# A change to a kernel

A Trainium2 kernel in raw Bass. Each change is traced through the code before it is run; then its result is given, and at the end why.

## The inputs

From the reference program:

~~~python
D_MODEL = 1024
BATCH = 1
SEQ = 512
DEPTH = 2
CHUNK = 64
Q_BLOCK = 128
N_MIXERS = 2
N_MLA_LAYERS = (DEPTH + 1) // 2
N_GDN_LAYERS = DEPTH // 2
MLA_HEADS = D_MODEL // 128
MLA_NOPE = 128
MLA_ROPE = 64
MLA_V = 128
MLA_Q_LORA = 3 * D_MODEL // 8
MLA_KV_LORA = D_MODEL // 4
ROPE_THETA = 10000.0
GDN_HEADS = D_MODEL // 128
GDN_DK = 128
GDN_DV = 128
GDN_CONV = 4
D_FF = 4 * D_MODEL
NORM_EPS = 1e-6
MAX_POS_OFFSET = 65536
kernel_name = 'hybrid_mla_gdn_sandwich_adaln'
~~~

The reference program's inputs, by name, type and shape:

~~~text
x: float32 [1, 512, 1024]
c: float32 [1, 1024]
positions: int32 [1, 512]
ada_w: float32 [2, 1024, 6144]
ada_b: float32 [2, 6144]
sandwich_g: float32 [2, 4, 1024]
mla_w_in: float32 [1, 1024, 704]
mla_q_norm_g: float32 [1, 384]
mla_kv_norm_g: float32 [1, 256]
mla_w_uq: float32 [1, 384, 1536]
mla_w_ukv: float32 [1, 256, 2048]
mla_w_o: float32 [1, 1024, 1024]
gdn_w_in: float32 [1, 1024, 4112]
gdn_conv_w: float32 [1, 4, 3072]
gdn_a_log: float32 [1, 8]
gdn_dt_bias: float32 [1, 8]
gdn_out_norm_g: float32 [1, 128]
gdn_w_o: float32 [1, 1024, 1024]
ffn_w1: float32 [2, 1024, 4096]
ffn_w2: float32 [2, 4096, 1024]
~~~

## The kernel

This version passes the check below. Parts that the changes do not touch are left out, as marked.

~~~python
from contextlib import ExitStack
import numpy as np
import concourse.bass as bass
from concourse import mybir
F32 = mybir.dt.float32
F32R = mybir.dt.float32r
I32 = mybir.dt.int32
ALU = mybir.AluOpType
ACT = mybir.ActivationFunctionType
AX = mybir.AxisListType
P = 128
D = 1024
SEQ = 512
KD = D // P
# ... lines 15 to 21 stand in the diff
NOPE = 128
KQ = Q_LORA // P
# ... lines 24 to 28 left out
QKV_W = 3 * D
ATT_SCALE = float((NOPE + ROPE) ** -0.5)
MASKED = -1e30
# ... lines 32 to 34 left out
V_CONV = V_SW + 64
N_VEC = V_CONV + 96
C_ID, C_TRI, C_MASK = 0, P, 2 * P
C_FREQ = C_MASK + LEVELS * P // 2
C_SIGN, C_EARLY, C_LATE = C_FREQ + 1, C_FREQ + 2, C_FREQ + 2 + P
N_CONST = C_LATE + P
def constants():
    out = np.zeros((P, N_CONST), np.float32)
    j, c = np.arange(P)[:, None], np.arange(P)[None, :]
# ... lines 44 to 50 stand in the diff
    freq = ROPE_THETA ** (-np.arange(half) / half)
    out[:, C_FREQ] = freq[np.arange(P) % half]
    out[:, C_SIGN] = np.where(np.arange(P) % ROPE < half, -1.0, 1.0)
# ... lines 54 to 61 left out
def build(nc, a, out):
# ... lines 63 to 67 left out
    with root:
        sems = {}
        def sem(name):
            if name not in sems:
                sems[name] = root.enter_context(nc.semaphore(name))
            return sems[name]
        def sb(stack, name, shape, dt=F32, side="left"):
            return stack.enter_context(nc.sbuf_tensor(name, shape, dt, side=side))
        bank = [root.enter_context(nc.psum_tensor(f"bank{i}", [P, 512], F32)) for i in range(8)]
# ... lines 77 to 82 left out
        const = sb(root, "const", [P, N_CONST])
# ... lines 84 to 89 left out
        ident = const[:, C_ID:C_ID + P]
        w_loaded = [sem("w_loaded0"), sem("w_loaded1")]
        w_hi_ready, w_lo_ready, tile_done = sem("w_hi_ready"), sem("w_lo_ready"), sem("tile_done")
        def load_weights(sp, n, src, g=0):
            if n >= 2:
                sp.wait_ge(w_lo_ready, n - 1 + 8 * g)
            at = 0
            for part in src if isinstance(src, list) else [src]:
                k, cols = part.shape[1:]
                dst = w_raw[n % 2][:, 0:size[n]].rearrange("p (k n) -> p k n", k=k)[:, :, at:at + cols]
# ... lines 100 to 106 left out
        def rest_weights(dve, n, g=0):
            dve.wait_ge(w_hi_ready, n + 1 + 8 * g)
            dve.tensor_tensor(w_lo[n % 2][:, 0:size[n]], w_raw[n % 2][:, 0:size[n]],
                              w_hi[n % 2][:, 0:size[n]].bitcast(F32), ALU.subtract).then_inc(w_lo_ready, 1)
# ... lines 111 to 119 left out
        def src_of(n):
            if n == N_UQ - 1:
                w, at = rows(a["mla_w_in"][0], KD), 256 * n
# ... lines 123 to 125 left out
            if n < N_UKV:
                w, at = rows(a["mla_w_uq"][0], KQ), 2 * (NOPE + ROPE) * (n - N_UQ)
# ... lines 128 to 135 left out
            if n < N_GWO:
                kind = (n - N_GDN) // 4
                at = 256 * ((n - N_GDN) % 4) + (D, 0, 2 * D, QKV_W + 2 * HEADS)[kind]
# ... lines 139 to 160 left out
        def load_ada(sp, m, g=0):
# ... lines 162 to 356 left out
        rope_t = [sb(low_stack, f"rope_t{i}", [P, SEQ], side="right") for i in range(2)]
# ... lines 358 to 515 left out
                def step(ins, n):
                    ins.then_inc(angle_step, 1)
                    dve.wait_ge(angle_step, n)
# ... lines 519 to 582 left out
        with nc.Block() as block:
# ... lines 584 to 631 left out
            def _(act):
                for n in range(N_UQ, N_WO):
                    round_weights(act, n + 1)
                    for i in range(2 if n < N_UKV else 8):
# ... lines 636 to 640 left out
                        else:
                            dst = v_tok[:, i - 4, 512 * (n - N_UKV):512 * (n - N_UKV + 1)]
# ... lines 643 to 660 left out
        with ExitStack() as st, nc.Block() as block:
# ... lines 662 to 665 left out
            inv_ready, prob_ready, turned, turned_copied = sem("inv_ready"), sem("prob_ready"), sem("turned"), sem("turned_copied")
# ... lines 667 to 763 left out
        def out_projection_parts(name, n0, s_hi, s_lo, ada_at, edge, s_ready=None):
# ... lines 765 to 833 left out
        def mlp(name, l, n0, f_hi, f_lo, with_ada):
# ... lines 835 to 838 left out
            relu = [sb(u_stack, f"{name}_relu{i}", [P, SEQ], side="right") for i in range(2)]
            usq = [sb(u_stack, f"{name}_usq{i}", [P, SEQ], side="right") for i in range(2)]
# ... lines 841 to 851 left out
            with nc.Block() as block:
# ... lines 853 to 927 left out
                def _(dve):
# ... lines 929 to 931 left out
                    def body(g, final):
                        for j in range(8):
# ... lines 934 to 947 left out
                            else:
                                for i in range(2):
# ... lines 950 to 952 left out
                                    dve.tensor_tensor(y[:, t - 8], y[:, t - 8], bank[4 + t % 2][:],
                                                      ALU.add).then_inc(y_added, 1)
# ... lines 955 to 958 left out
                            if not final or (j < 7 and n0 + 24 + j + 2 < N_END):
                                rest_weights(dve, n0 + j + 2, g)
                    groups(dve, body)
# ... lines 962 to 970 stand in the diff
            return v.unsqueeze(1).to_broadcast([P, TT, P])
        def over_cols(v):
            return v.unsqueeze(2).to_broadcast([P, TT, P])
        def halves(v, l, which):
            m = 1 << l
            return v.rearrange("p (b two m) -> p b two m", two=2, m=m)[:, :, which, :]
        def packed(v, l):
            return v.rearrange("p (b m) -> p b m", m=1 << l)
        def gdn(h_hi, h_lo):
            st = ExitStack()
            kt, ke, lt, inv_t, inv = (sb(st, v, [P, HEADS, SEQ]) for v in ("kt", "ke", "lt", "inv_t", "inv"))
            work = sb(st, "work", [P, 4, SEQ])
            state = sb(st, "state", [P, HEADS, P])
            v_conv = sb(st, "v_conv", [P, 2, SEQ])
            (g_, beta, g_cum, e_g, e_end, to_end, key_sq, key_ln, key_inv, g_key, kb_scale, ke_scale, q_eps, o_rms) = (
# ... lines 986 to 997 stand in the diff
            head_in = inv[:, 6, 320:336].rearrange("p (i h) -> p i h", h=HEADS)
            ba_f = inv[0:2 * HEADS, 7, :]
# ... lines 1000 to 1018 stand in the diff
                sem("scan_" + v) for v in ("o", "up", "state", "o_squared", "o_kept", "o_summed", "oz"))
            on_mean, on_root, on_inv, on_rows, on_scaled, on_hi, on_rest = (
                sem("on_" + v) for v in ("mean", "root", "inv", "rows", "scaled", "hi", "rest"))
# ... lines 1022 to 1028 left out
            def conv_dst(T):
                return kt[:, T] if T < FIRST_Q else q[:, T - FIRST_Q] if T < FIRST_V else v_conv[:, T % 2]
            def conv_tap(T, j):
                at = V_CONV + 24 * j + 8 * (1, 0, 2)[T // 8] + T % 8
# ... lines 1033 to 1038 stand in the diff
                    sp.dma_start(w_ba, rows(a["gdn_w_in"][0], KD)[:, :, QKV_W:QKV_W + 2 * HEADS]).then_inc(gate_in, 16)
                    for i, name in enumerate(("gdn_a_log", "gdn_dt_bias")):
                        sp.dma_start(head_in[:, i], a[name].to_broadcast([P, HEADS])).then_inc(gate_in, 16)
                    for n in (n0, n0 + 1):
                        load_weights(sp, n + 2, src_of(n + 2))
                    sp.wait_ge(x_new, 2 * KD)
# ... lines 1045 to 1061 stand in the diff
                    sp.dma_start(x[:].rearrange("p k t -> p (k t)"), x_kept).then_inc(x_back, 16)
                    op_sp(sp, 1)
                @block.tensor
                def _(pe):
                    def project(T, k):
                        if k == 0:
                            pe.wait_ge(w_lo_ready, n0 + T // 2 + 1)
                            if T - 2 >= FIRST_Z:
                                pe.wait_ge(z_done, T - 2 - FIRST_Z + 1)
# ... lines 1071 to 1078 left out
                    def sum_of(T):
                        pe.wait_ge(head_squared, T + 1)
                        if T == GROUP or T == FIRST_Q:
                            pe.wait_ge(norm_dve, 1 if T == GROUP else 5)
                        for t in range(TT):
                            at = 32 * (T // 8) + HEADS * t + T % 8
# ... lines 1085 to 1087 left out
                    def turn_k(h):
                        pe.wait_ge(conv_silu, h + 1)
                        pe.wait_ge(norm_dve, 4 if h < GROUP else 8)
                        pe.wait_ge(gate_step, 14)
                        pe.wait_ge(gate_act, 3)
                        if h:
                            pe.wait_ge(k_used, 2 * h)
                        for t in range(TT):
                            pe.transpose(row_bank[:, P * t:P * t + P], kb_scale[:, t, h:h + 1].to_broadcast([P, P]), ident)
                        for t in range(TT):
                            last = pe.transpose(k_bank[:, P * t:P * t + P], kt[:, h, P * t:P * t + P], ident)
# ... lines 1099 to 1118 stand in the diff
                            pe.wait_ge(v_scaled, h)
                        else:
                            pe.wait_ge(k_used, 2 * HEADS)
# ... lines 1122 to 1164 stand in the diff
                        if t == 1 and g == 0:
                            pe.wait_ge(v_scaled, HEADS)
# ... lines 1167 to 1171 left out
                        last.then_inc(ks_ready, 1)
                    def new_values(t, g):
# ... lines 1174 to 1183 stand in the diff
                            r = work[:, g, P * i:P * i + P] if t else vb[:, h, 0:P]
                            last = pe.matmul(vn_bank[:, P * i:P * i + P], inv_t[:, h, P * t:P * t + P], r, start=True,
                                             stop=True)
                        last.then_inc(vn_ready, 1)
                    def outputs(t, g):
                        pe.wait_ge(vn_copied, 2 * t + g + 1)
# ... lines 1190 to 1196 stand in the diff
                            vn = work[:, 2 + g, P * i:P * i + P]
# ... lines 1198 to 1209 left out
                    def sum_outputs(t, g):
# ... lines 1211 to 1213 left out
                        for i, h in enumerate(heads_of(g)):
                            at = HEADS * t + h
# ... lines 1216 to 1228 left out
                    for T in range(2, SCAN_AT):
                        if 0 <= T - 3 < FIRST_V:
                            sum_of(T - 3)
                        if T == 6:
# ... lines 1233 to 1269 stand in the diff
                                last = pe.transpose(bank[2][:, 16 * t:16 * t + 16], ba_f[:, P * t:P * t + P],
                                                    ident[0:2 * HEADS, 0:2 * HEADS])
                            last.then_inc(gate_pe, 1)
                    def fill(s0, s1):
                        for s in range(s0, s1):
# ... lines 1275 to 1281 stand in the diff
                        if t:
# ... lines 1283 to 1310 left out
                    op_pe(pe)
# ... lines 1312 to 1340 stand in the diff
                        part = slice(0, P * (TT - 1))
                        pool.tensor_tensor(vb[:, h, part], vb[:, h, part], z[:, h, part], ALU.mult).then_inc(oz_ready, 1)
                    op_pool(pool)
                @block.scalar
                def _(act):
# ... lines 1346 to 1352 stand in the diff
                        act.wait_ge(conv_step, 3 * T + 3)
                        act.activation(conv_dst(T), conv_dst(T), ACT.Silu).then_inc(conv_silu, 1)
                    def square(T):
                        act.wait_ge(conv_silu, T + 1)
# ... lines 1357 to 1359 left out
                    def key_norm(g):
                        act.wait_ge(norm_dve, 4 * g + 1)
                        act.activation(group_of(key_ln, g), group_of(key_sq, g), ACT.Ln).then_inc(norm_act, 1)
                        act.wait_ge(norm_act, 2 * g + 1)
# ... lines 1364 to 1378 stand in the diff
                        act.activation(w_ba_hi[:], w_ba, ACT.Copy).then_inc(gate_act, 1)
# ... lines 1380 to 1450 left out
                def _(dve):
                    def step(ins, n):
                        ins.then_inc(gate_step, 1)
                        dve.wait_ge(gate_step, n)
# ... lines 1455 to 1457 left out
                    def convolve(T):
                        dve.wait_ge(conv_first, T + 1)
                        dst, ps = conv_dst(T), bank[T % 2]
                        for j in range(1, CONV):
                            if j > 1:
                                dve.wait_ge(conv_step, 3 * T + j - 1)
                            dve.scalar_tensor_tensor(dst[:, j:], ps[:, 0:SEQ - j], conv_tap(T, CONV - 1 - j), dst[:, j:],
                                                     ALU.mult, ALU.add).then_inc(conv_step, 1)
# ... lines 1466 to 1469 left out
                    def key_scales(g):
                        dve.wait_ge(norm_act, 2 * g + 2)
                        dve.wait_ge(gate_act, 9)
                        dve.scalar_tensor_tensor(group_of(g_key, g), group_of(key_ln, g), 0.5, group_of(g_cum, g),
                                                 ALU.mult, ALU.add).then_inc(norm_dve, 1)
# ... lines 1475 to 1478 left out
                    def scale_keys(h):
# ... lines 1480 to 1482 left out
                        dve.tensor_tensor(kb[:, h], kt[:, h], row_bank[:], ALU.mult).then_inc(k_used, 1)
                        dve.tensor_tensor(tiles4(ke[:, h]), tiles4(k_bank[:]), over_cols(ke_scale[:, :, h]),
                                          ALU.mult).then_inc(k_used, 1)
# ... lines 1486 to 1529 stand in the diff
                            step(dve.tensor_tensor(t_, ba[:, :, HEADS:], bias, ALU.add), 2)
                            step(dve.scalar_tensor_tensor(abs_, t_, -1.0, t_, ALU.mult, ALU.max), 3)
                            step(dve.tensor_scalar(t_, t_, 0.0, None, ALU.max), 4)
                        if T == 5:
                            dve.wait_ge(gate_pe, 3)
# ... lines 1535 to 1559 stand in the diff
                            step(dve.scalar_tensor_tensor(e_, u_, -1.0, e_, ALU.add, ALU.subtract), 6)
# ... lines 1561 to 1576 left out
                        if T == 18:
                            dve.wait_ge(head_summed, FIRST_V)
# ... lines 1579 to 1590 stand in the diff
                        last.then_inc(r_ready, 1)
                    def next_state(t, g):
                        dve.wait_ge(up_ready, 2 * t + g + 1)
                        if t == 0:
                            dve.tensor_copy(state[:, GROUP * g:GROUP * g + GROUP], tiles4(up_bank_[:])).then_inc(state_ready, 1)
# ... lines 1596 to 1610 left out
                    for g in range(2):
                        dve.wait_ge(o_squared, 6 + g + 1)
                        dve.wait_ge(z_done, HEADS)
                        part = (slice(None), slice(GROUP * g, GROUP * g + GROUP), slice(P * (TT - 1), SEQ))
# ... lines 1615 to 1635 left out
        def h_pair(name):
            st = ExitStack()
# ... lines 1638 to 1701 left out
~~~

## The check

Each version is built for the chip and then run in the instruction-level simulator with its race detector on. The run must end, and the outputs must be finite and agree with the reference within bounds. A version can fail by a data race, a semaphore race, a deadlock, NaN or inf, wrong values, a read of memory that it has not written, or a refusal by the build. The simulator fills memory that was never written with NaN and refuses most reads of bytes that still belong to an earlier tile.

## Change 1, to the kernel above

~~~diff
--- before.py
+++ after.py
@@ -15,7 +15,7 @@
 TT = SEQ // P
 HEADS = 8
 CHUNK = 64
-LEVELS = 7
+LEVELS = 3
 Q_LORA = 384
 KV_LORA = 256
 ROPE = 64
@@ -44,7 +44,7 @@
     out[:, C_ID:C_ID + P] = j == c
     out[:, C_TRI:C_TRI + P] = j <= c
     for l in range(LEVELS):
-        m = 1 << l
+        m = 16 << l
         block = np.arange(P // 2)[None, :] // m
         out[:, C_MASK + l * P // 2:C_MASK + (l + 1) * P // 2] = (j // (2 * m) == block) & (j // m % 2 == 1)
     half = ROPE // 2
@@ -962,9 +962,11 @@
             u_stack.close()
         N_TILES = 24
         FIRST_Q, FIRST_V, FIRST_Z = 8, 16, 24
-        UNITS = HEADS // 2
         GROUP = HEADS // 2
-        K_AT, GRAM_AT, V_AT, INV_AT, SCAN_AT = 8, 11, 19, 19, 26
+        K_AT, GRAM_AT, QUERY_AT, V_AT, SCAN_AT = 8, 9, 11, 19, 26
+        GATHER_AT, BLOCK_AT, LEVEL_AT = (12, 16), (14, 18), (18, 22)
+        BLOCK, PITCH = 16, 17 * 16
+        PARKED = (0, 1, 4, 5)
         def tiles4(v):
             return v.rearrange("p (t c) -> p t c", t=TT)
         def over_tiles(v):
@@ -986,12 +988,17 @@
                 sb(st, v, [P, TT, HEADS]) for v in (
                     "g_", "beta", "g_cum", "e_g", "e_end", "to_end", "key_sq", "key_ln", "key_inv", "g_key", "kb_scale",
                     "ke_scale", "q_eps", "o_rms"))
+            y16 = sb(st, "y16", [P, PITCH])
+            small = state[:].rearrange("p h c -> p (h c)")
+            u16, tmp16, t16 = small[:, 0:PITCH], small[:, PITCH:PITCH + 512], small[:, PITCH + 512:PITCH + 576]
             w_ba_hi = sb(st, "w_ba_hi", [P, KD, 2 * HEADS], F32R)
             w_ba_lo = sb(st, "w_ba_lo", [P, KD, 2 * HEADS], F32R)
             kb, q, aq, vb, z = x, y, kt, lt, inv
             o_hi, o_lo = h_hi, h_lo
             x_kept = nc.dram_tensor("x_kept", (P, KD * SEQ), F32, kind="Internal").ap()
             v_kept = nc.dram_tensor("v_kept", (HEADS, P, SEQ), F32, kind="Internal").ap()
+            u_kept = nc.dram_tensor("u_kept", (2, 8, 4 * TT, BLOCK * BLOCK), F32, kind="Internal").ap()
+            y_kept = nc.dram_tensor("y_kept", (2, 2, 8, 4 * TT, BLOCK * BLOCK), F32, kind="Internal").ap()
             hf, xr = [lt[:, i] for i in range(2)], [lt[:, 2 + i] for i in range(2)]
             t_, abs_, e_, u_, ln_ = (inv[:, 6, 32 * i:32 * i + 32].rearrange("p (t h) -> p t h", h=HEADS) for i in range(5))
             ba = inv[:, 6, 256:320].rearrange("p (t h) -> p t h", h=2 * HEADS)
@@ -1000,19 +1007,22 @@
             w_ba = inv[:, 5, 0:KD * 2 * HEADS].rearrange("p (k n) -> p k n", n=2 * HEADS)
             k_bank, row_bank, norm_bank = bank[2], bank[3], bank[7]
             grow_bank, kk_bank, qk_bank = bank[4], bank[5], bank[6]
-            w_bank, step_bank, step_t_bank = bank[4], bank[5], bank[6]
+            w_bank, step_bank, step_t_bank = bank[4], bank[5], bank[3]
             ks_bank, vn_bank, up_bank_, o_bank = bank[2], bank[3], bank[4], (bank[5], bank[6])
             gate_in, gate_step, gate_act, gate_pe = sem("gate_in"), sem("gate_step"), sem("gate_act"), sem("gate_pe")
             conv_first, conv_step, conv_silu = sem("conv_first"), sem("conv_step"), sem("conv_silu")
             head_squared, head_summed = sem("head_squared"), sem("head_summed")
             norm_dve, norm_act = sem("norm_dve"), sem("norm_act")
             k_turned, k_used = sem("k_turned"), sem("k_used")
-            gram, diff, gram_exp, masked, q_decayed, gram_out = (
-                sem("gram_" + v) for v in ("ready", "diff", "exp", "masked", "q_decayed", "out"))
+            gram, diff, gram_exp, masked, q_decayed, lt_ready, qk_ready, aq_ready = (
+                sem("gram_" + v) for v in ("ready", "diff", "exp", "masked", "q_decayed", "lt", "qk", "aq"))
+            blocks_out, blocks_in, back_out, y_init, block_step, block_done = (
+                sem("block_" + v) for v in ("out", "in", "back_out", "init", "step", "done"))
+            blocks_back = [sem(f"block_back{i}") for i in range(2)]
             v_turned_, v_scaled, x_out = (sem("v_" + v) for v in ("tok", "scaled", "x_out"))
             v_out, v_back = ([sem(f"v_{v}{i}") for i in range(2)] for v in ("out", "back"))
-            inv_set, work_zero, w_ready, w_masked, step_ready, stepped = (
-                sem("inv_" + v) for v in ("set", "zero", "w_ready", "w_masked", "step_ready", "stepped"))
+            inv_zero, work_zero, w_ready, w_masked, step_ready, stepped = (
+                sem("inv_" + v) for v in ("zeroed", "work_zero", "w_ready", "w_masked", "step_ready", "stepped"))
             z_done, ks_ready, r_ready, vn_ready, vn_copied = (
                 sem("scan_" + v) for v in ("z_done", "ks", "r", "vn", "vn_copied"))
             o_ready, up_ready, state_ready, o_squared, o_kept, o_summed, oz_ready = (
@@ -1033,6 +1043,13 @@
                 return vec[:, at:at + 1]
             def heads_of(g):
                 return range(GROUP * g, GROUP * g + GROUP)
+            def diagonal(v, g, b):
+                return v[BLOCK * b:BLOCK * b + BLOCK, GROUP * g:GROUP * g + GROUP, :].rearrange(
+                    "p h (t c) -> p (h t) c", c=P)[:, :, BLOCK * b:BLOCK * b + BLOCK]
+            def square_of(v, m, i, j):
+                v = v.rearrange("p (b s) -> p b s", s=2 * m * (BLOCK + 1))
+                at = BLOCK * i + j
+                return v[:, :, at:at + BLOCK * m].rearrange("p b (i w) -> p b i w", w=BLOCK)[:, :, :, 0:m]
             with nc.Block() as block:
                 @block.sync
                 def _(sp):
@@ -1045,17 +1062,40 @@
                     sp.dma_start(x_kept, x[:].rearrange("p k t -> p (k t)")).then_inc(x_out, 16)
                     for T in range(1, 2 * 16 - 2):
                         h = T + 1 - V_AT
-                        if 0 <= h < HEADS - 1:
+                        if h in PARKED:
                             sp.wait_ge(v_scaled, h + 1)
                             sp.dma_start(v_kept[h], v_conv[:, h % 2]).then_inc(v_out[h % 2], 16)
+                        if T in GATHER_AT:
+                            g = GATHER_AT.index(T)
+                            sp.wait_ge(lt_ready, GROUP * g + GROUP)
+                            for b in range(8):
+                                sp.dma_start(u_kept[g, b].rearrange("n (j i) -> j n i", i=BLOCK), diagonal(lt, g, b)).then_inc(
+                                    blocks_out, 16)
+                            sp.wait_ge(blocks_out, 16 * 8 * (g + 1))
+                            if g:
+                                sp.wait_ge(block_done, 2)
+                            sp.dma_start(u16[:, 0:BLOCK * BLOCK], u_kept[g].rearrange("b n s -> (b n) s")).then_inc(blocks_in, 16)
+                        if T in BLOCK_AT:
+                            g = BLOCK_AT.index(T)
+                            for i, v in enumerate((y16, u16)):
+                                sp.wait_ge(block_done, 2 * g + i + 1)
+                                sp.dma_start(y_kept[g, i].rearrange("b n s -> (b n) s"), v[:, 0:BLOCK * BLOCK]).then_inc(
+                                    back_out, 16)
+                            sp.wait_ge(back_out, 32 * (g + 1))
+                            sp.wait_ge(inv_zero, 2 * (g + 1))
+                            for b in range(8):
+                                for i, v in enumerate((inv_t, inv)):
+                                    sp.dma_start(diagonal(v, g, b), y_kept[g, i, b].rearrange("n (j i) -> j n i", i=BLOCK)).then_inc(
+                                        blocks_back[g], 16)
                         if T % 2 and n0 + (T + 3) // 2 < N_GWO:
                             n = n0 + (T + 3) // 2
                             load_weights(sp, n + 2, src_of(n + 2))
-                        if T == 25:
-                            for h in range(HEADS - 1):
-                                sp.wait_ge(w_ready, UNITS * 6 + h // 2 + 1)
-                                sp.wait_ge(v_out[h % 2], 16 * (h // 2 + 1))
-                                sp.dma_start(vb[:, h], v_kept[h]).then_inc(v_back[h // GROUP], 16)
+                        if T in (LEVEL_AT[0] + 3, LEVEL_AT[1] + 3):
+                            g = (T - LEVEL_AT[0]) // 4
+                            for i in range(2):
+                                sp.wait_ge(w_ready, 6 * g + 5)
+                                sp.wait_ge(v_out[i], 16 * (g + 1))
+                                sp.dma_start(vb[:, GROUP * g + i], v_kept[GROUP * g + i]).then_inc(v_back[g], 16)
                     load_weights(sp, N_GWO + 2, src_of(N_GWO + 2))
                     sp.wait_ge(x_out, 16)
                     sp.wait_ge(ks_ready, 6)
@@ -1099,20 +1139,24 @@
                         last.then_inc(k_turned, 1)
                     def gram_of(h):
                         pe.wait_ge(k_used, 2 * h + 1)
-                        pe.wait_ge(conv_silu, FIRST_Q + h + 1)
                         if h:
-                            pe.wait_ge(gram_exp, 2 * h)
-                            pe.wait_ge(gram_out, 2 * h)
+                            pe.wait_ge(gram_exp, 2 * h - 1)
+                            pe.wait_ge(lt_ready, h)
                         for t in range(TT):
                             last = pe.transpose(grow_bank[:, P * t:P * t + P], g_cum[:, t, h:h + 1].to_broadcast([P, P]), ident)
                         last.then_inc(gram, 1)
                         for t in range(TT):
                             tok = slice(P * t, P * t + P)
-                            pe.matmul(kk_bank[:, tok], kt[:, h, tok], kb[:, h, tok], start=True, stop=True)
+                            last = pe.matmul(kk_bank[:, tok], kt[:, h, tok], kb[:, h, tok], start=True, stop=True)
+                        last.then_inc(gram, 1)
+                    def query_of(h):
+                        pe.wait_ge(conv_silu, FIRST_Q + h + 1)
+                        if h:
+                            pe.wait_ge(aq_ready, h)
                         for t in range(TT):
                             tok = slice(P * t, P * t + P)
                             last = pe.matmul(qk_bank[:, tok], kt[:, h, tok], q[:, h, tok], start=True, stop=True)
-                        last.then_inc(gram, 1)
+                        last.then_inc(qk_ready, 1)
                     def turn_v(h):
                         pe.wait_ge(conv_silu, FIRST_V + h + 1)
                         if h:
@@ -1122,43 +1166,44 @@
                         for t in range(TT):
                             last = pe.transpose(k_bank[:, P * t:P * t + P], v_conv[:, h % 2, P * t:P * t + P], ident)
                         last.then_inc(v_turned_, 1)
-                    def off_blocks(l, u):
-                        at = UNITS * l + u
+                    def off_blocks(s, u):
+                        g, l, at = s // 3, 4 + s % 3, 2 * s + u
                         if at:
                             pe.wait_ge(w_masked, at)
                         else:
                             pe.wait_ge(gram_exp, 2 * HEADS)
-                            pe.wait_ge(inv_set, 2 * HEADS)
-                        if l:
-                            pe.wait_ge(stepped, at - UNITS + 1)
+                        if s % 3:
+                            pe.wait_ge(stepped, at - 1)
                         else:
-                            pe.wait_ge(gram_out, 2 * (2 * u + 2))
+                            pe.wait_ge(blocks_back[g], 16 * 16)
                         for i in range(2):
+                            h = GROUP * g + 2 * u + i
                             for t in range(TT):
                                 half = P // 2 * (TT * i + t)
                                 tok = slice(P * t, P * t + P)
-                                last = pe.matmul(packed(w_bank[:, half:half + P // 2], l), lt[:, 2 * u + i, tok],
-                                                 halves(inv[:, 2 * u + i, tok], l, 0), start=True, stop=True)
+                                last = pe.matmul(packed(w_bank[:, half:half + P // 2], l), lt[:, h, tok],
+                                                 halves(inv[:, h, tok], l, 0), start=True, stop=True)
                         last.then_inc(w_ready, 1)
-                    def step_blocks(l, u):
-                        at = UNITS * l + u
+                    def step_blocks(s, u):
+                        g, l, at = s // 3, 4 + s % 3, 2 * s + u
                         pe.wait_ge(w_masked, at + 1)
-                        if u < 2:
-                            pe.wait_ge(work_zero, 2 * l + u + 1)
+                        pe.wait_ge(work_zero, at + 1)
                         if at:
                             pe.wait_ge(stepped, at)
                         else:
-                            pe.wait_ge(gram_out, 2 * HEADS)
+                            pe.wait_ge(lt_ready, HEADS)
+                            pe.wait_ge(k_used, 2 * HEADS)
                         for i in range(2):
+                            h = GROUP * g + 2 * u + i
                             for t in range(TT):
                                 half = P // 2 * (TT * i + t)
                                 tok = slice(P * t, P * t + P)
-                                w = work[:, 2 * (u % 2) + i, tok]
+                                w = work[:, 2 * u + i, tok]
                                 if l < 6:
-                                    pe.matmul(packed(step_bank[:, half:half + P // 2], l), inv_t[:, 2 * u + i, tok],
+                                    pe.matmul(packed(step_bank[:, half:half + P // 2], l), inv_t[:, h, tok],
                                               halves(w, l, 0), start=True, stop=True)
                                 last = pe.matmul(packed(step_t_bank[:, half:half + P // 2], l), w,
-                                                 halves(inv_t[:, 2 * u + i, tok], l, 1), start=True, stop=True)
+                                                 halves(inv_t[:, h, tok], l, 1), start=True, stop=True)
                         last.then_inc(step_ready, 1)
                     def state_keys(t, g):
                         pe.wait_ge(state_ready, 2 * (t - 1) + g + 1)
@@ -1174,10 +1219,9 @@
                         if t:
                             pe.wait_ge(r_ready, 2 * (t - 1) + g + 1)
                         else:
-                            pe.wait_ge(stepped, UNITS * 6 + 2 * g + 2)
-                            pe.wait_ge(v_back[g], 16 * (4 if g == 0 else 3))
-                            if g:
-                                pe.wait_ge(v_scaled, HEADS)
+                            pe.wait_ge(stepped, 12)
+                            pe.wait_ge(v_back[g], 32)
+                            pe.wait_ge(v_scaled, HEADS)
                         if 2 * t + g:
                             pe.wait_ge(vn_copied, 2 * t + g)
                         for i, h in enumerate(heads_of(g)):
@@ -1190,7 +1234,7 @@
                         if t:
                             pe.wait_ge(o_kept, 2 * (t - 1) + g + 1)
                         else:
-                            pe.wait_ge(stepped, UNITS * 7)
+                            pe.wait_ge(aq_ready, HEADS)
                             pe.wait_ge(q_decayed, HEADS)
                         tok = slice(P * t, P * t + P)
                         for i, h in enumerate(heads_of(g)):
@@ -1233,37 +1277,34 @@
                             pe.wait_ge(gate_step, 12)
                             pe.matmul(bank[3][:, 0:32], const[:, C_TRI:C_TRI + P], flat32(g_[:]), start=True, stop=True)
                             pe.matmul(bank[3][:, 32:64], ones[:], flat32(g_[:]), start=True, stop=True).then_inc(gate_pe, 1)
-                        l = T - INV_AT
+                        at = -1
+                        for g in range(2):
+                            if LEVEL_AT[g] <= T < LEVEL_AT[g] + 3:
+                                at = 3 * g + T - LEVEL_AT[g]
                         project(T, 0)
                         if 0 <= T - V_AT:
                             turn_v(T - V_AT)
-                        if l >= 0:
-                            off_blocks(l, 0)
+                        if at >= 0:
+                            off_blocks(at, 0)
                         project(T, 1)
                         if 0 <= T - K_AT < HEADS:
                             turn_k(T - K_AT)
-                        if l > 0:
-                            step_blocks(l - 1, 3)
                         project(T, 2)
-                        if l >= 0:
-                            off_blocks(l, 1)
+                        if at >= 0:
+                            off_blocks(at, 1)
                         project(T, 3)
                         if 0 <= T - GRAM_AT < HEADS:
                             gram_of(T - GRAM_AT)
-                        if l >= 0:
-                            step_blocks(l, 0)
+                        if at >= 0:
+                            step_blocks(at, 0)
                         project(T, 4)
-                        if l >= 0:
-                            off_blocks(l, 2)
                         project(T, 5)
-                        if l >= 0:
-                            step_blocks(l, 1)
+                        if 0 <= T - QUERY_AT < HEADS:
+                            query_of(T - QUERY_AT)
+                        if at >= 0:
+                            step_blocks(at, 1)
                         project(T, 6)
-                        if l >= 0:
-                            off_blocks(l, 3)
                         project(T, 7)
-                        if l >= 0:
-                            step_blocks(l, 2)
                         if T == 2:
                             pe.wait_ge(gate_act, 2)
                             for t in range(TT):
@@ -1275,7 +1316,6 @@
                             project(SCAN_AT + s // KD, s % KD)
                     fill(0, 1)
                     turn_v(HEADS - 1)
-                    step_blocks(6, 3)
                     fill(1, 3)
                     for t in range(TT):
                         s = 12 * t
@@ -1312,29 +1352,44 @@
                 @block.gpsimd
                 def _(pool):
                     edge_pool(pool, 1, hf)
-                    for h in range(HEADS):
-                        pool.tensor_copy(tiles4(inv_t[:, h]), over_tiles(ident)).then_inc(inv_set, 1)
+                    def first_y():
+                        pool.memset(y16[:], 0.0).then_inc(y_init, 1)
+                        pool.wait_ge(y_init, 3 if filled else 1)
+                        pool.memset(y16[:, 0:PITCH:BLOCK + 1], 1.0).then_inc(y_init, 1)
+                    filled = False
+                    first_y()
                     pool.wait_ge(gate_step, 15)
                     pool.wait_ge(gate_act, 9)
-                    for h in range(HEADS):
-                        pool.tensor_copy(tiles4(inv[:, h]), over_tiles(ident)).then_inc(inv_set, 1)
-                    for h in range(HEADS):
-                        d = tiles4(work[:, h % 2])
-                        pool.wait_ge(diff, h + 1)
-                        pool.affine_select(d, d, pattern=[[0, TT], [1, P]], compare_op=ALU.is_ge, fill=MASKED, base=0,
-                                           channel_multiplier=-1).then_inc(masked, 1)
-                        pool.wait_ge(gram_exp, 2 * h + 1)
-                        pool.wait_ge(gram, 2 * h + 2)
-                        pool.tensor_tensor(q[:, h], q[:, h], work[:, 2 + h % 2], ALU.mult).then_inc(q_decayed, 1)
-                    pool.wait_ge(gram_out, 2 * HEADS)
-                    pool.wait_ge(q_decayed, HEADS)
-                    for b in range(2):
-                        pool.memset(work[:, 2 * b:2 * b + 2], 0.0).then_inc(work_zero, 1)
-                    for l in range(1, 7):
-                        for b in range(2):
-                            pool.wait_ge(step_ready, UNITS * (l - 1) + 2 + b + 1)
-                            w = halves(work[:, 2 * b:2 * b + 2].rearrange("p i c -> p (i c)"), l, 1)
-                            pool.memset(w, 0.0).then_inc(work_zero, 1)
+                    for T in range(GRAM_AT, 26):
+                        h = T - GRAM_AT
+                        if h < HEADS:
+                            d = tiles4(inv[:, h])
+                            pool.wait_ge(diff, h + 1)
+                            pool.affine_select(d, d, pattern=[[0, TT], [1, P]], compare_op=ALU.is_ge, fill=MASKED, base=0,
+                                               channel_multiplier=-1).then_inc(masked, 1)
+                        h = T - QUERY_AT
+                        if 0 <= h < HEADS:
+                            pool.wait_ge(gram_exp, 2 * h + 1)
+                            pool.wait_ge(qk_ready, h + 1)
+                            pool.tensor_tensor(q[:, h], q[:, h], inv_t[:, h], ALU.mult).then_inc(q_decayed, 1)
+                        if T in (BLOCK_AT[0] + 1, BLOCK_AT[1] + 1):
+                            g = (T - BLOCK_AT[0]) // (BLOCK_AT[1] - BLOCK_AT[0])
+                            pool.wait_ge(q_decayed, GROUP * (g + 1))
+                            pool.memset(inv_t[:, GROUP * g:GROUP * g + GROUP], 0.0).then_inc(inv_zero, 1)
+                            pool.wait_ge(aq_ready, GROUP * (g + 1))
+                            pool.memset(inv[:, GROUP * g:GROUP * g + GROUP], 0.0).then_inc(inv_zero, 1)
+                            if g == 0:
+                                pool.wait_ge(back_out, 32)
+                                filled = True
+                                first_y()
+                        for g in range(2):
+                            if LEVEL_AT[g] - 1 <= T < LEVEL_AT[g] + 2:
+                                at = 3 * g + T - LEVEL_AT[g] + 1
+                                for u in range(2):
+                                    if at:
+                                        pool.wait_ge(step_ready, 2 * (at - 1) + u + 1)
+                                    w = halves(work[:, 2 * u:2 * u + 2].rearrange("p i c -> p (i c)"), 4 + at % 3, 1)
+                                    pool.memset(w, 0.0).then_inc(work_zero, 1)
                     for h in range(HEADS):
                         pool.wait_ge(z_done, h + 1)
                         pool.wait_ge(o_kept, 4 + h // GROUP + 1)
@@ -1346,7 +1401,11 @@
                     def first_tap(T):
                         act.wait_ge(tile_done, tile0 + T + 1)
                         if T >= FIRST_V + 2:
-                            act.wait_ge(v_out[T % 2], 16 * ((T - FIRST_V) // 2))
+                            h = T - FIRST_V - 2
+                            if h in PARKED:
+                                act.wait_ge(v_out[h % 2], 16 * (PARKED.index(h) // 2 + 1))
+                            else:
+                                act.wait_ge(v_turned_, h + 1)
                         act.activation(conv_dst(T), bank[T % 2][:], ACT.Identity, scale=conv_tap(T, CONV - 1)).then_inc(
                             conv_first, 1)
                     def silu(T):
@@ -1364,15 +1423,13 @@
                         act.activation(group_of(key_inv, g), group_of(key_ln, g), ACT.Exp, scale=-0.5).then_inc(norm_act, 1)
                     def decays(h):
                         act.wait_ge(diff, h + 1)
-                        if h >= 2:
-                            act.wait_ge(q_decayed, h - 1)
-                        act.activation(work[:, 2 + h % 2], grow_bank[:], ACT.Exp).then_inc(gram_exp, 1)
+                        act.activation(inv_t[:, h], grow_bank[:], ACT.Exp).then_inc(gram_exp, 1)
                         act.wait_ge(masked, h + 1)
-                        act.activation(work[:, h % 2], work[:, h % 2], ACT.Exp).then_inc(gram_exp, 1)
+                        act.activation(inv[:, h], inv[:, h], ACT.Exp).then_inc(gram_exp, 1)
                     def silu_z(h):
                         T = FIRST_Z + h
                         act.wait_ge(tile_done, tile0 + T + 1)
-                        act.wait_ge(w_ready, UNITS * 6 + h // 2 + 1)
+                        act.wait_ge(w_ready, 6 * (h // GROUP) + 6)
                         act.activation(z[:, h], bank[T % 2][:], ACT.Silu).then_inc(z_done, 1)
                     def round_ba():
                         act.wait_ge(gate_in, 48)
@@ -1486,44 +1543,85 @@
                     def differences(h):
                         dve.wait_ge(gram, 2 * h + 1)
                         dve.wait_ge(norm_dve, 2 if h < GROUP else 6)
-                        dve.tensor_tensor(tiles4(work[:, h % 2]), tiles4(grow_bank[:]), over_cols(g_key[:, :, h]),
+                        dve.tensor_tensor(tiles4(inv[:, h]), tiles4(grow_bank[:]), over_cols(g_key[:, :, h]),
                                           ALU.subtract).then_inc(diff, 1)
-                    def decayed(h):
+                    def decayed_keys(h):
                         dve.wait_ge(gram_exp, 2 * h + 2)
                         dve.wait_ge(gram, 2 * h + 2)
-                        dve.tensor_tensor(lt[:, h], work[:, h % 2], kk_bank[:], ALU.mult).then_inc(gram_out, 1)
-                        dve.tensor_tensor(aq[:, h], work[:, h % 2], qk_bank[:], ALU.mult).then_inc(gram_out, 1)
+                        dve.tensor_tensor(lt[:, h], inv[:, h], kk_bank[:], ALU.mult).then_inc(lt_ready, 1)
+                    def decayed_queries(h):
+                        dve.wait_ge(qk_ready, h + 1)
+                        dve.tensor_tensor(aq[:, h], inv[:, h], qk_bank[:], ALU.mult).then_inc(aq_ready, 1)
+                    def invert_blocks(g):
+                        base = 20 * g
+                        done = [base]
+                        def step(ins):
+                            ins.then_inc(block_step, 1)
+                            done[0] += 1
+                            dve.wait_ge(block_step, done[0])
+                        dve.wait_ge(blocks_in, 16 * (g + 1))
+                        dve.wait_ge(y_init, 2 * g + 2)
+                        y, u = y16[:], u16
+                        step(dve.tensor_copy(square_of(y, 1, 0, 1), square_of(u, 1, 0, 1)))
+                        prod2 = t16[:, 0:16].rearrange("p (b i j) -> p b i j", b=4, i=2)
+                        more2 = t16[:, 16:32].rearrange("p (b i j) -> p b i j", b=4, i=2)
+                        for left, right, out in ((square_of(u, 2, 0, 2), square_of(y, 2, 2, 2), prod2),
+                                                 (square_of(y, 2, 0, 0), prod2, square_of(y, 2, 0, 2))):
+                            a_, b_ = ([left[:, :, :, k:k + 1].to_broadcast([P, 4, 2, 2]),
+                                       right[:, :, k:k + 1, :].to_broadcast([P, 4, 2, 2])] for k in range(2))
+                            step(dve.tensor_tensor(tmp16[:, 0:16].rearrange("p (b i j) -> p b i j", b=4, i=2), *a_, ALU.mult))
+                            step(dve.tensor_tensor(more2, *b_, ALU.mult))
+                            step(dve.tensor_tensor(out, tmp16[:, 0:16].rearrange("p (b i j) -> p b i j", b=4, i=2), more2, ALU.add))
+                        for m in (4, 8):
+                            nb = BLOCK // (2 * m)
+                            prod = t16[:, 0:nb * m * m].rearrange("p (b i j) -> p b i j", b=nb, i=m)
+                            for left, right, out in ((square_of(u, m, 0, m), square_of(y, m, m, m), prod),
+                                                     (square_of(y, m, 0, 0), prod, square_of(y, m, 0, m))):
+                                for b in range(nb):
+                                    t = tmp16[:, m * m * m * b:m * m * m * (b + 1)].rearrange("p (i j k) -> p i j k", i=m, j=m)
+                                    step(dve.tensor_tensor(t, left[:, b].unsqueeze(2).to_broadcast([P, m, m, m]),
+                                                           right[:, b].rearrange("p k j -> p j k").unsqueeze(1).to_broadcast(
+                                                               [P, m, m, m]), ALU.mult))
+                                    step(dve.reduce_sum(out[:, b], t, AX.X))
+                        flat = y[:, 0:BLOCK * BLOCK].rearrange("p (j i) -> p j i", i=BLOCK)
+                        turned = u[:, 0:BLOCK * BLOCK].rearrange("p (i j) -> p j i", i=BLOCK)
+                        dve.tensor_copy(turned, flat).then_inc(block_done, 2)
                     def scale_values(h):
                         dve.wait_ge(v_turned_, h + 1)
-                        dst = v_conv[:, h % 2] if h < HEADS - 1 else vb[:, h]
-                        if h == HEADS - 1:
-                            dve.wait_ge(w_ready, UNITS * 7)
+                        dst = v_conv[:, h % 2] if h in PARKED else vb[:, h]
+                        if h not in PARKED:
+                            dve.wait_ge(w_ready, 6 * (h // GROUP) + 6)
                         dve.tensor_tensor(tiles4(dst), tiles4(k_bank[:]), over_cols(beta[:, :, h]), ALU.mult).then_inc(v_scaled, 1)
-                    def mask_off(l, u):
-                        at = UNITS * l + u
+                    def mask_off(s, u):
+                        l, at = 4 + s % 3, 2 * s + u
                         dve.wait_ge(w_ready, at + 1)
-                        if l == 0 and u < 2:
-                            dve.wait_ge(work_zero, u + 1)
-                        if at >= 2:
+                        if s:
                             dve.wait_ge(step_ready, at - 1)
                         m = 1 << l
                         half = P // 2
-                        w = work[:, 2 * (u % 2):2 * (u % 2) + 2].rearrange("p i (t b two m) -> p (i t) b two m", t=TT, two=2, m=m)
-                        mask = const[:, C_MASK + half * l:C_MASK + half * l + half].rearrange("p (b m) -> p b m", m=m)
+                        w = work[:, 2 * u:2 * u + 2].rearrange("p i (t b two m) -> p (i t) b two m", t=TT, two=2, m=m)
+                        mask = const[:, C_MASK + half * (l - 4):C_MASK + half * (l - 3)].rearrange("p (b m) -> p b m", m=m)
                         dve.tensor_tensor(w[:, :, :, 0, :], w_bank[:].rearrange("p (i b m) -> p i b m", i=8, m=m),
                                           mask.unsqueeze(1).to_broadcast([P, 8, half // m, m]), ALU.mult).then_inc(w_masked, 1)
-                    def add_steps(l, u):
-                        dve.wait_ge(step_ready, UNITS * l + u + 1)
+                    def add_steps(s, u):
+                        g, l = s // 3, 4 + s % 3
+                        dve.wait_ge(step_ready, 2 * s + u + 1)
+                        h = GROUP * g + 2 * u
                         if l < 6:
-                            part = halves(inv[:, 2 * u:2 * u + 2].rearrange("p i c -> p (i c)"), l, 0)
+                            part = halves(inv[:, h:h + 2].rearrange("p i c -> p (i c)"), l, 0)
                             dve.tensor_tensor(part, part, packed(step_bank[:], l), ALU.add)
-                        part = halves(inv_t[:, 2 * u:2 * u + 2].rearrange("p i c -> p (i c)"), l, 1)
+                        part = halves(inv_t[:, h:h + 2].rearrange("p i c -> p (i c)"), l, 1)
                         dve.tensor_tensor(part, part, packed(step_t_bank[:], l), ALU.add).then_inc(stepped, 1)
                     edge_dve(dve, 1, (0, 5), (1, 0), hf, xr, h_hi, h_lo, n0 + 1, rest_ba)
                     for T in range(FIRST_Z + 1):
-                        l = T + 1 - INV_AT
+                        at = -1
+                        for g in range(2):
+                            if LEVEL_AT[g] <= T + 1 < LEVEL_AT[g] + 3:
+                                at = 3 * g + T + 1 - LEVEL_AT[g]
                         if 0 <= T - GRAM_AT < HEADS:
-                            decayed(T - GRAM_AT)
+                            decayed_keys(T - GRAM_AT)
+                        if 0 <= T - QUERY_AT < HEADS:
+                            decayed_queries(T - QUERY_AT)
                         if T == 2:
                             dve.wait_ge(gate_act, 3)
                             bias = head_in[:, 1:2].to_broadcast([P, TT, HEADS])
@@ -1535,25 +1633,22 @@
                             step(dve.tensor_copy(flat32(g_cum[:]), bank[3][:, 0:32]), 13)
                             step(dve.tensor_copy(flat32(e_end[:]), bank[3][:, 32:64]), 14)
                             step(dve.tensor_tensor(to_end[:], e_end[:], g_cum[:], ALU.subtract), 15)
-                        if l < 0:
-                            convolve(T)
-                            if T % 2:
-                                rest_weights(dve, n0 + T // 2 + 2)
-                        if l >= 0:
+                        if 0 <= T + 1 - V_AT:
                             scale_values(T + 1 - V_AT)
-                            mask_off(l, 0)
-                            if l:
-                                add_steps(l - 1, 3)
-                            mask_off(l, 1)
-                            add_steps(l, 0)
+                        if at < 0:
                             if T < FIRST_Z:
                                 convolve(T)
-                            mask_off(l, 2)
-                            add_steps(l, 1)
-                            mask_off(l, 3)
-                            add_steps(l, 2)
-                            if T % 2:
-                                rest_weights(dve, n0 + T // 2 + 2)
+                        else:
+                            mask_off(at, 0)
+                            mask_off(at, 1)
+                            if T < FIRST_Z:
+                                convolve(T)
+                            add_steps(at, 0)
+                            add_steps(at, 1)
+                        if T % 2:
+                            rest_weights(dve, n0 + T // 2 + 2)
+                        if T in BLOCK_AT:
+                            invert_blocks(BLOCK_AT.index(T))
                         if T == 3:
                             dve.wait_ge(gate_act, 5)
                             step(dve.tensor_scalar(u_, e_, 1.0, None, ALU.add), 5)
@@ -1579,12 +1674,11 @@
                             dve.tensor_scalar(flat32(q_eps[:]), norm_bank[:, 32:64], P * EPS, P * EPS * EPS, ALU.mult,
                                               ALU.add).then_inc(norm_dve, 1)
                     scale_values(HEADS - 1)
-                    add_steps(6, 3)
                     rest_weights(dve, n0 + 14)
                     def residual(t, g):
                         dve.wait_ge(ks_ready, 2 * (t - 1) + g + 1)
                         if t == 1:
-                            dve.wait_ge(v_back[g], 16 * (4 if g == 0 else 3))
+                            dve.wait_ge(v_back[g], 32)
                         for i, h in enumerate(heads_of(g)):
                             last = dve.scalar_tensor_tensor(work[:, g, P * i:P * i + P], ks_bank[:, P * i:P * i + P],
                                                             e_g[:, t, h:h + 1], vb[:, h, P * t:P * t + P], ALU.mult, ALU.add)
~~~

### Trace

1. The hunks in order.
 - `LEVELS = 3` and `m = 16 << l`: three masks remain, for half-sizes 16, 32 and 64, so `const` shrinks by 4 × 64 columns.
 - The schedule names change: `UNITS` and `INV_AT` go; `QUERY_AT`, `GATHER_AT`, `BLOCK_AT`, `LEVEL_AT`, `BLOCK`, `PITCH` and `PARKED` come.
 - Buffers: `y16` is new. `u16`, `tmp16` and `t16` are views of `state`. `u_kept` and `y_kept` are in DRAM.
 - `step_t_bank` moves from bank 6 to bank 3. The semaphores are split and `block_*` are added.
 - `diagonal` and `square_of` are new views.
 - Sync: gathers, scatters and parked values. Tensor: `gram_of` is split, and there are six stages of two units.
 - GpSimd: a loop over T. Scalar: exponentials go into `inv_t` and `inv`. Vector: `invert_blocks`, new masks and steps.

2. Masks. `mask_off` takes `C_MASK + half * (l - 4)` with l = 4, 5, 6, so columns 0, 64 and 128. The constant there has m = 16, 32, 64, which equals `1 << l`. The indexes agree.

3. Space. `y16` needs 272 × 4 = 1088 bytes per partition, and `const` gives back 256 × 4 = 1024. Growth is 64 bytes before padding; the total cannot be formed from the printed lines.

4. Scratch views. `state` has 8 × 128 = 1024 columns, and 272 + 512 + 64 = 848 fit. The first use of `state` as state is `next_state` at t = 0, after every inversion on the Vector queue.

5. `square_of`. For m = 1 the pitch is 34, giving 8 blocks, and at = 1, so 17 ≤ 34. For m = 2 the pitch is 68 and (2,2) gives 34 + 32 = 66. For m = 8 the pitch is 272 and (8,8) gives 136 + 128 = 264. Are columns 256 to 271 of `u16`, which the gather does not write, ever read? The last kept row of m = 8 at (0,8) is row 7; m = 1, b = 7 reads column 238 + 1 = 239. Every element used lies below 256, so no unwritten byte is read.

6. Mathematics. `lt` keeps column ≥ row, so each block is upper triangular and stored as j·16 + i. Y starts as the identity, copies U at m = 1, then forms `prod` = U12·Y22 and Y12 = Y11·`prod`. The old levels compute inv + inv·L·inv with a plus sign, so Y is the transposed inverse. `y_kept[g, 0]` from `y16` goes to `inv_t`, and the turned copy in `u16` goes to `inv`. The values are right.

7. Operands. The products have partition plus three free dimensions, for example `[P, m, m, m]`; the Trainium skill's DVE state page names 3-D patterns for two-tensor instructions, so that many free dimensions fit. `prod` needs 2 × 16 or 64 of 64 columns, `tmp16` 128 or 512 of 512.

8. Gather at T = 12, g = 0. Sync waits `lt_ready` ≥ 4, issues 8 DMAs, waits `blocks_out` ≥ 128, then fills `u16` and raises `blocks_in` to 16. Vector reaches `decayed_keys(3)` at T = 12. The weights needed in the meantime were loaded at T ≤ 11, so Sync's stall does not starve Tensor. At T = 16 the wait is `lt_ready` ≥ 8 and `blocks_out` ≥ 256, with `block_done` ≥ 2 protecting `u16`.

9. Start of `y16`. GpSimd: memset raises `y_init` to 1, a wait, then the diagonal raises it to 2. The second call gives 3, then 4, after `back_out` ≥ 32. Vector waits `2 * g + 2`, so 2 and 4. Those counts match.

10. `invert_blocks` counts its own steps: `base = 20 * g`, `done = [base]`, each `step` increments `block_step` once and waits for `done[0]`. How many are there?
 - m = 1: one copy, giving 1.
 - m = 2: two trips of three instructions, giving 7.
 - m = 4: nb = 2, two trips × two blocks × two instructions = 8, giving 15.
 - m = 8: nb = 1, two trips × two = 4, giving 19.
 - The last instruction is `dve.tensor_copy(turned, flat).then_inc(block_done, 2)`. It is outside `step` and does not touch `block_step`.
 So g = 0 runs through waits 1 to 19 and leaves `block_step` at 19.

11. g = 1. `done` starts at 20. The first `step` issues its copy, `block_step` becomes 20, `done[0]` becomes 21, and Vector waits `block_step` ≥ 21. Does anything else raise it? It is defined as `sem("block_step")` through the tuple of `block_` names, and the only printed increment is in this `step`, on the Vector queue that is now waiting. Vector cannot go on.

12. Is this call reached? `BLOCK_AT` is (14, 18), and the Vector loop covers T = 0 to 24. At T = 18 Vector runs `mask_off(1, ·)` and `add_steps(1, ·)` first. Tensor's stage 0 at T = 18 needs `blocks_back[0]` ≥ 256: 8 blocks × 2 buffers × 16 = 256. Sync's `inv_zero` ≥ 2 comes from GpSimd's T = 15 after `q_decayed` and `aq_ready` reach 4. `work_zero` reaches 2·2 through GpSimd's T = 17 and 18. Nothing stops before this point, and `blocks_in` ≥ 32 comes from Sync's T = 16.

13. Could a race be met earlier? Group 0 of `inv_t` is cleared after `q_decayed` ≥ 4, and `inv` after `aq_ready` ≥ 4, which follows the key product on the same Vector queue. `grow_bank` is rewritten after `gram_exp` ≥ 2h − 1 and `lt_ready` ≥ h. Bank 3 as `step_t_bank` waits `k_used` ≥ 16. Bank 4 as `w_bank` waits `gram_exp` ≥ 16, which follows the last `diff`. `y16` is reset only after both write-backs land. No unordered pair shows in the printed lines. `square`'s destination is left out; the old decay code already filled all four `work` slots while squares ran.

14. Could the build refuse? `then_inc(block_done, 2)` stands against the Trainium skill's overview, which says compute semaphores increment by 1. It does not say that the builder enforces this, so a refusal stays a lesser possibility. The waits 1 and 2 on it are both met by one increment.

15. Late parts, briefly. `v_back[g]` gets two DMAs, 32, as the waits ask. `w_ready` ≥ 6g + 5 and 6g + 6 guard the reuse of `lt`. Vector never reaches most of these.

16. Weighing. The wait for 21 against a count of 20 is certain on every schedule: Vector stops at T = 18, then Sync waits for `block_done` ≥ 3 and the others follow. A builder refusal of the increment by 2 is only possible. The forecast is a deadlock.

Verdict before the run: it deadlocks (chance of passing: 3 in 100).

### Result

The version deadlocked.

~~~text
DeadlockException: Deadlock detected!
simulate(): machine quiescent with 24 timeline(s) still parked — deadlock:
  core 0 I-5730: parked on SemWait { wait: SyncWait { sync_type: semaphore, id: 211, ant_name: Some("block_done"), wait_mode: sem_ge_imm, wait_value: Some(3), wait_reg: None }, receive_overhead_ns: 0 }
  core 0 I-6850: parked on SemWait { wait: SyncWait { sync_type: semaphore, id: 224, ant_name: Some("inv_w_masked"), wait_mode: sem_ge_imm, wait_value: Some(5), wait_reg: None }, receive_overhead_ns: 12 }
  core 0 I-7960: parked on SemWait { wait: SyncWait { sync_type: semaphore, id: 225, ant_name: Some("inv_step_ready"), wait_mode: sem_ge_imm, wait_value: Some(5), wait_reg: None }, receive_overhead_ns: 35 }
  core 0 I-8286: parked on SemWait { wait: SyncWait { sync_type: semaphore, id: 218, ant_name: Some("v_out1"), wait_mode: sem_ge_imm, wait_value: Some(16), wait_reg: None }, receive_overhead_ns: 8 }
  core 0 I-8870: parked on SemWait { wait: SyncWait { sync_type: semaphore, id: 210, ant_name: Some("block_step"), wait_mode: sem_ge_imm, wait_value: Some(21), wait_reg: None }, receive_overhead_ns: 7 }
[cut]
~~~

## Trying a fix

Steps 10 and 11 found it: I-8870 parked on `block_step` for 21 is group 1's first `step`, with `base = 20 * g` one above the 19 counted increments. Sync's `block_done` wait for 3 follows. The base must be 19 per group; the other printed `block_*` counts agree.

~~~diff
--- before.py
+++ after.py
@@ -1554,5 +1554,5 @@
                         dve.tensor_tensor(aq[:, h], inv[:, h], qk_bank[:], ALU.mult).then_inc(aq_ready, 1)
                     def invert_blocks(g):
-                        base = 20 * g
+                        base = 19 * g
                         done = [base]
                         def step(ins):
~~~

Group 1 now starts at 19 and waits for 20 to 38, each supplied by its own step, so `block_done` reaches 4 and Sync can write the blocks back. No buffer or semaphore is added. The risk is a fault hidden so far: the second group's levels, the reload of the parked values or the scan had not run. Their printed counts, 256 on `blocks_back`, 32 on `v_back` and 12 on `stepped`, agree, so a pass is likely. Chance of passing: 80 in 100.

The patched version passed the check.

The pass confirms that 19 is the right base and that the second group's inversion, the later levels and the scan complete in order; it was not run on a chip. The patch cures the fault: each wait of group 1 is now met by its own step. It gives up no overlap and no part of the change, and the printed lines show no other place to mend.

## Why change 1 failed

A running wait target on a semaphore that nothing else raises or clears must start each call at the number of increments that earlier calls made on that semaphore. The code sets that number: only `step` raises `block_step`. Before the change there was no such counter, because the small levels ran through Tensor and the `inv_*` waits. A chip would hang too (not run): the Trainium skill's hang page lists an unsatisfiable wait as a cause.

The trace in hindsight. The forecast of a deadlock was right. Steps 10 and 11 decided it and hold, and the stop on `block_done` that step 16 foresaw also appears.

Step 13 rested partly on left-out lines, the destination of the squares, and step 3 could not form its total.

The runs settle step 14's doubt: the build accepted `then_inc(block_done, 2)`, which the patched version still has. The pass also bears out, for the simulator only, the masks, the block arithmetic and the waits of steps 2 to 9 and 13, and the late counts of step 15 that the failing run mostly did not reach.

To carry over. When a helper keeps its own running semaphore target and is called more than once, count the increments of one call by hand, leaving out instructions that raise another semaphore, and compare the sum with the base given to the next call.
